# A change to a kernel

A Trainium2 kernel in raw Bass. Each change is traced through the code before it is run; then its result is given, and at the end why.

## The inputs

From the reference program:

~~~python
D_MODEL = 1024
BATCH = 1
SEQ = 256
DEPTH = 2
DEC_BATCH = 8
DEC_SEQ = 8
PAST_LEN = 1024
PAGE_SIZE = 128
N_A = DEPTH // 2
N_B = DEPTH - N_A
GLA_HEADS = 4
GLA_DK = D_MODEL // 2
GLA_DV = D_MODEL
GLA_DKH = GLA_DK // GLA_HEADS
GLA_DVH = GLA_DV // GLA_HEADS
GLA_GATE_RANK = 16
GLA_GATE_TAU = 16.0
GLA_CHUNK = 64
GLA_IN = 2 * GLA_DK + 2 * GLA_DV + GLA_GATE_RANK
FOX_HEADS = 8
FOX_HD = D_MODEL // FOX_HEADS
FOX_DIM = FOX_HEADS * FOX_HD
FOX_BLOCK_Q = 128
FOX_BF_MIN = 2.0
FOX_BF_MAX = 12.0
KV_OUT = 2 * FOX_DIM + FOX_HEADS
N_EXPERTS = 64
TOP_K = 8
N_GROUPS = 8
TOPK_GROUPS = 4
D_EXPERT = 256
D_SHARED = 256
ROUTED_SCALE = 2.5
EXPERT_BLOCK = 128
DEEPNORM_ALPHA = (2 * DEPTH) ** 0.25
DEEPNORM_BETA = (8 * DEPTH) ** -0.25
LN_EPS = 1e-5
RMS_EPS = 1e-6
kernel_name = 'yoco_gla_fox_moe_decoder_step'
~~~

The reference program's inputs, by name, type and shape:

~~~text
x_prompt: float32 [1, 256, 1024]
x_sample: float32 [8, 8, 1024]
c_prompt: float32 [1, 1024]
c_sample: float32 [8, 1024]
state_gla: float32 [1, 8, 4, 128, 256]
cache_k: float32 [80, 128, 8, 128]
cache_v: float32 [80, 128, 8, 128]
cache_logf: float32 [80, 128, 8]
page_table: int32 [8, 8]
gla_w_in: float32 [1, 1024, 3088]
gla_w_a2: float32 [1, 16, 512]
gla_b_a: float32 [1, 512]
gla_norm_g: float32 [1, 256]
gla_w_o: float32 [1, 1024, 1024]
kv_w_mod: float32 [1024, 2048]
kv_b_mod: float32 [2048]
kv_w: float32 [1024, 2056]
fox_b_f: float32 [8]
fox_w_q: float32 [1, 1024, 1024]
fox_w_o: float32 [1, 1024, 1024]
ada_w: float32 [2, 1024, 6144]
ada_b: float32 [2, 6144]
ln_g: float32 [2, 2, 1024]
ln_b: float32 [2, 2, 1024]
router_w: float32 [2, 1024, 64]
router_bias: float32 [2, 64]
exp_w_gate: float32 [2, 64, 1024, 256]
exp_w_up: float32 [2, 64, 1024, 256]
exp_w_down: float32 [2, 64, 256, 1024]
sh_w_gate: float32 [2, 1024, 256]
sh_w_up: float32 [2, 1024, 256]
sh_w_down: float32 [2, 256, 1024]
~~~

## The kernel

This version passes the check below. Parts that the changes do not touch are left out, as marked.

~~~python
from contextlib import ExitStack
import concourse.bass as bass
import numpy as np
from concourse import mybir
F32 = mybir.dt.float32
I32 = mybir.dt.int32
ALU = mybir.AluOpType
ACT = mybir.ActivationFunctionType
AX = mybir.AxisListType.X
ds = bass.ds
P = 128
D = 1024
KT = D // P
SEQ, DB, DT = 256, 8, 8
# ... lines 15 to 18 left out
TILES = [(0, 128), (128, 128), (256, 64)]
ST = 2
GH, GK, GV, RANK, CHUNK = 4, 128, 256, 16, 64
GD = GH * GK
TAU = 16.0
FH, HD = 8, 128
# ... lines 25 to 39 left out
ADA_N = 28
W_IN_N = 3072
FIRST_ADA = 4
ADA_DIRECT = 4
GLA_FIRST = 4
ADA_AFTER = [2] * GLA_FIRST
# ... lines 46 to 52 left out
class BankRing:
    def __init__(self, sem, name, banks, jobs, fixed={}):
        self.banks, self.at, self.so_far = banks, {}, {}
# ... lines 56 to 65 left out
    def bank(self, job):
        return self.banks[self.at[job][1]]
# ... lines 68 to 71 left out
    def wait_full(self, eng, job):
        n, k = self.at[job]
        eng.wait_ge(self.full[k], n + 1)
    def is_full(self, job):
        return self.full[self.at[job][1]]
    def is_free(self, job):
        return self.free[self.at[job][1]]
    def wait_freed(self, eng, job):
        n, k = self.at[job]
        eng.wait_ge(self.free[k], n + 1)
# ... lines 82 to 85 left out
class Steps:
    def __init__(self, eng, sem):
        self.eng, self.sem, self.base, self.n = eng, sem, 0, 0
    def do(self, ins):
        ins.then_inc(self.sem, 1)
        self.n += 1
    def settle(self):
        self.eng.wait_ge(self.sem, self.base + self.n)
    def run(self, ins):
        self.do(ins)
        self.settle()
# ... lines 97 to 144 left out
def hybrid_trunk_step(nc, W, O):
    ctx = ExitStack()
    sems = {}
    def sem(name):
        if name not in sems:
            sems[name] = ctx.enter_context(nc.semaphore(name))
        return sems[name]
# ... lines 152 to 157 left out
    with ctx:
# ... lines 159 to 170 left out
        mgate = sb("mgate", [P, 2, D])
        ln = sb("ln", [P, 2, D])
        work = sb("work", [P, 12200])
        ident = sb("ident", [P, P])
        ones = sb("ones", [P, P])
        upto = sb("upto", [P, P])
        before = sb("before", [P, P])
        upto64 = sb("upto64", [P, P])
        after64 = sb("after64", [P, P])
        upto8 = sb("upto8", [64, 64])
        after8 = sb("after8", [64, 64])
        group64 = sb("group64", [P, 2])
        group8 = sb("group8", [64, 8])
# ... lines 184 to 193 left out
        w_small = sb("w_small", [P, KT, 64])
        w_a2 = sb("w_a2", [RANK, GD])
# ... lines 196 to 208 left out
        psum = [ctx.enter_context(nc.psum_tensor(f"bank{i}", [P, 512], F32)) for i in range(8)]
# ... lines 210 to 222 left out
        gs = carve(3 * D, 3, D)
        la = carve(3 * GD, 3, GD)
        qz_all = carve(GH * 576)
        decay = psum[4][:, 0:GH * DB]
        qz64 = qz_all[:, 0:GH * 384].rearrange("p (h n) -> p h n", h=GH)
        qz8 = qz_all[:, :].rearrange("p (h n) -> p h n", h=GH)
        s_in = carve(2 * D, 2, D)
        row_of = s_in[:, 0, 0:4 * P].rearrange("p (i n) -> p i n", i=4)
# ... lines 231 to 237 stand in the diff
        e_cum = mshift[:, 0, 0:GD]
        e_end = mshift[:, 0, GD:2 * GD]
        kd = mshift[:, 1, 0:GD]
        qdT = mshift[:, 1, GD:2 * GD].rearrange("p (h t) -> p h t", h=GH)
        kdT = mgate[:, 0, 0:GD].rearrange("p (h t) -> p h t", h=GH)
        kem = [mgate[:, 0, GD:2 * GD], kd]
        z_neg = mgate[:, 1, GD:2 * GD]
        v = u
        cursor[0] = 0
        ysh = carve(3 * D, 3, D)
# ... lines 248 to 268 left out
        small = flat_s[:, 6 * 3 * NE:6 * 3 * NE + 128]
# ... lines 270 to 298 left out
        lf = carve(3 * FH, 3, FH)
# ... lines 300 to 311 left out
        def tile_rows(t):
            return TILES[t][1]
# ... lines 314 to 323 left out
        events = {
# ... lines 325 to 328 left out
            + ["ps_full", "p_turned", "po_full"] * (2 * FH - 3) + ["p_turned", "po_full"] * 2 + ["po_full"] + moe_pe,
            "act_event": ["c_silu", "cT_ready", "alrT_ready"] + ["z_log_ready"] * 3
# ... lines 331 to 337 stand in the diff
            + ["kem_ready"] + sum([["kem_ready"] * (b < DB - 1) + ["sup_ready"] + ["ada_added"] * sample_ada(b)
                                   for b in range(DB)], []) + moe_dve + ["lf_neg_ready", "lf_ready", "f_ready", "fT_ready"]
# ... lines 340 to 347 left out
        def wait(eng, event, n):
            eng.wait_ge(sem(owner_of[event]), counts[event][n - 1])
# ... lines 350 to 372 left out
        turn = BankRing(sem, "turn", [3, 4], turn_jobs)
        alone = [n for n in range(ADA_N) if not FIRST_ADA <= n < FIRST_ADA + sum(ADA_AFTER)]
        adas = BankRing(sem, "ada", [2, 6], range(ADA_N), {n: 0 for n in alone})
# ... lines 376 to 381 left out
        def plan():
            ada = 0
# ... lines 384 to 425 left out
        def weights_landed(eng, key):
            unit, fills, _ = wr.items[key]
# ... lines 428 to 466 left out
        def lin_pieces(job, t):
            bank = psum[lin.bank(job)]
# ... lines 469 to 480 left out
        def _(sp):
# ... lines 482 to 499 left out
            def load_shared(l):
                stage = f"moe{l}"
                turn.wait_full(sp, (stage, 1, 1))
# ... lines 503 to 505 left out
                for dst, w in ((sh_gate, W["sh_w_gate"]), (sh_up, W["sh_w_up"])):
                    sp.dma_start(dst, w[l].rearrange("(p c) n -> p c n", c=KT)).then_inc(sem("shared_loaded"), 16)
# ... lines 508 to 576 left out
        def _(pool):
            run = Steps(pool, sem("pool_step"))
            def triangle(out, compare, base, pattern, cm, fill=0.0):
                run.run(pool.affine_select(out=out, in_=out, pattern=pattern, compare_op=compare, fill=fill,
                                           base=base, channel_multiplier=cm))
            run.do(pool.memset(cT[:, :, :], 0.0))
            run.do(pool.memset(ident[:, :], 1.0))
            run.settle()
# ... lines 585 to 610 stand in the diff
                triangle(blocks, ALU.is_ge, 0, [[-w, size], [0, w]], 1)
                triangle(blocks, ALU.is_ge, w - 1, [[w, size], [0, w]], -1)
            triangle(upto64[:, :], ALU.is_ge, 0, [[1, P]], -1)
            triangle(upto8[:, :], ALU.is_ge, 0, [[1, 64]], -1)
            triangle(after64[:, :], ALU.is_ge, -1, [[-1, P]], 1)
            triangle(after8[:, :], ALU.is_ge, -1, [[-1, 64]], 1)
            for m, w in ((group64, 64), (group8, 8)):
                size = m.shape[1]
# ... lines 619 to 628 stand in the diff
            run.do(pool.iota(pair0[:, :].bitcast(I32), pattern=[[-TOPK, TOK]], base=NOBODY, channel_multiplier=0))
            run.do(pool.iota(nth[:, :].bitcast(I32), pattern=[[1, TOPK]], base=1, channel_multiplier=0))
            run.run(pool.memset(half_id[:, :], 0.0))
            triangle(half_id[:, :], ALU.is_ge, 63, [[0, 1]], -1, 1.0)
            run.do(pool.iota(ov_code[:, :].bitcast(I32), pattern=[[-1, (BLOCKS - 1) * NE]], base=1000 - NE,
                             channel_multiplier=0))
            run.settle()
# ... lines 636 to 639 left out
            pool.nop().then_inc(sem_const, 1)
            def store_ada(n):
                wait(pool, "ada_added", n + 1)
# ... lines 643 to 691 left out
            def overflow(l):
# ... lines 693 to 716 left out
                pool.nop().then_inc(sem("pairs_stored"), 1)
# ... lines 718 to 726 left out
            pool.nop().then_inc(sem("fox_cleared"), 1)
# ... lines 728 to 740 left out
            def fetch(b, s):
                for i in range(4):
                    row = bias_d[ds((s * 4 + i) * DB + b, 1), :]
                    pool.dma_start(key_bias[s][32 * i:32 * i + DT, :], row.to_broadcast([DT, CTX])).then_inc(sem(f"fetched{s}"), 16)
# ... lines 745 to 764 left out
        def _(act):
            run = Steps(act, sem("act_step"))
            small = sem("small_loaded")
            row = lambda ap, n: dram(ap, ap.offset, [[0, P], [1, n]])
            act.dma_start(ln[0:1, 0, :], W["c_prompt"]).then_inc(sem("c_loaded"), 16)
# ... lines 770 to 780 stand in the diff
                mod_wait(act, c + 1)
                at = c // 2 * 32 * D
                act.dma_start(dst[:, 0, :], dram(mod_d, at, [[0, P], [1, D]])).then_inc(landed, 16)
                act.dma_start(dst[0:DB * DT, 1, :], dram(mod_d, at + D, [[D, DB], [0, DT], [1, D]]))\
# ... lines 785 to 788 left out
            def load_gate(n):
                l, sub = divmod(n, 2)
                load_mod(n, mgate, "gate_" + "am"[sub], l, sem("gate_loaded"))
                load_norm(l, sub)
            def load_norm(l, sub):
                for i, w in enumerate((W["ln_g"], W["ln_b"])):
                    act.dma_start(ln[:, i, :], row(w[l, sub], D)).then_inc(sem("gate_loaded"), 16)
            def turned_tile(stage, t):
                t0, r = TILES[t]
                for half in range(2):
                    job = (stage, t, half)
                    turn.wait_full(act, job)
                    act.copy(uT[:, 4 * half:4 * half + 4, t0:t0 + r],
                             psum[turn.bank(job)][:, :].rearrange("p (c n) -> p c n", c=4)[:, :, 0:r])\
                       .then_inc(turn.is_free(job), 1)
# ... lines 804 to 806 left out
            def std_tile(n, t):
                r = tile_rows(t)
# ... lines 809 to 814 left out
            act.wait_ge(sem("c_loaded"), 32)
            act.activation(ln[0:9, 1, :], ln[0:9, 0, :], ACT.Silu).then_inc(signal("c_silu"), 1)
# ... lines 817 to 822 stand in the diff
               .then_inc(turn.is_free(("lf",)), 1)
            act.dma_start(b_a[:, :], row(W["gla_b_a"], GD)).then_inc(small, 16)
            act.dma_start(norm_g[:, :], row(W["gla_norm_g"], GV)).then_inc(small, 16)
            act.dma_start(b_f[:, :], row(W["fox_b_f"], FH)).then_inc(small, 16)
            act.dma_start(pages[:, :], W["page_table"].rearrange("(o b) n -> o (b n)", o=1)).then_inc(small, 16)
            for n in range(2):
                lin.wait_full(act, ("suf", n))
                act.copy(mgate[0:64, 1, n * 512:(n + 1) * 512], psum[lin.bank(("suf", n))][0:64, :])\
                   .then_inc(lin.is_free(("suf", n)), 1)
            lin.wait_drained(act, ("suf", 1))
            act.dma_start(bias_d[:, 0:PAST], mgate[0:64, 1, :]).then_inc(sem("bias_stored"), 16)
# ... lines 834 to 845 left out
            for j in range(GLA_FIRST):
# ... lines 847 to 858 left out
                if j == 0:
                    wait(act, "alr_full", 1)
                    act.copy(alrT[:, :], psum[7][0:RANK, 0:TOK]).then_inc(signal("alrT_ready"), 1)
# ... lines 862 to 880 stand in the diff
                wait(act, "dec_full", t + 1)
                act.activation(e_cum[0:r, :], psum[0][0:r, :], ACT.Exp)
                act.activation(kd[0:r, :], psum[0][0:r, :], ACT.Exp, scale=-1.0).then_inc(signal("e_ready"), 1)
# ... lines 884 to 889 stand in the diff
                run.do(act.copy(qdT[:, :, 0:r], bank3[:, :, 0:r]))
# ... lines 891 to 893 left out
                else:
                    act.wait_ge(sem("qz_cleared"), 1)
                    diag = qz8.rearrange("p h (g s) -> p h g s", s=72)[:, :, :, 0:8]
                    src = bank3[:, :, 0:64].rearrange("p h (g j) -> p h g j", g=8)
                run.settle()
                act.copy(diag, src).then_inc(signal("qdT_ready"), 1)
                if t == ST:
                    for n in range(ST):
                        gate_out(n)
                    for b in range(DB):
# ... lines 904 to 919 stand in the diff
                                         ACT.Square, accum_out=stat[0:r, h:h + 1])
                    run.run(ins)
                act.activation(stat[0:r, 48:52], stat[0:r, 0:4], ACT.Sqrt, scale=1.0 / GV, bias=eps[0:r, 1:2])\
# ... lines 923 to 936 stand in the diff
                def store_u(t):
                    t0, r = TILES[t]
                    u_ready(act, stage, t)
                    act.dma_start(u_d[2 * t0:2 * (t0 + r), :].rearrange("(p a) n -> p a n", a=2),
# ... lines 941 to 1012 left out
            def load_over_weights(l, j):
                col = act.value_load(ov_idx[0:1, ds(j, 1)], min_val=0, max_val=1023)
                with act.If(col < 512):
                    e = act.value_load(ov_e[0:1, ds(j, 1)], min_val=0, max_val=NE - 1)
                    act.dma_start(ring[:, 3:6, :].rearrange("p a n -> p (a n)"),
                                  W["exp_w"][l, ds(e, 1)].rearrange("o p n -> p (o n)")).then_inc(sem(f"over_w{l}"), 16)
# ... lines 1019 to 1032 left out
            def load_pairs(l):
                act.wait_ge(sem("pairs_stored"), l + 1)
                for n in range(6):
                    t, half = divmod(n, 2)
                    t0, r = TILES[t]
# ... lines 1038 to 1050 left out
            for (j, t), slot in KV_SLOTS:
# ... lines 1052 to 1056 left out
                t0, r = TILES[t]
# ... lines 1058 to 1061 left out
                else:
                    if slot >= 4:
                        n_before = (slot - 4) // 4 + 1
                        act.wait_ge(sem(f"kv_out{slot % 4}"), 16 * n_before)
                        if slot - 4 < 6:
                            turn.wait_full(act, ("kT",) + KV_SLOTS[slot - 4][0])
# ... lines 1068 to 1079 left out
            for t in range(2):
                act.dma_start(O["logf_prompt"][0, t * P:(t + 1) * P, :], lf[:, t, :]).then_inc(sem("v_stored"), 16)
            act.dma_start(O["logf_sample"].rearrange("b t h -> (b t) h"), lf[0:64, 2, :]).then_inc(sem("v_stored"), 16)
# ... lines 1083 to 1107 left out
            load_mod(2, mgate, "gate_a", 1, sem("gate_loaded"))
            act.dma_start(w_small[:, :, :], W["router_w"][1].rearrange("(p c) n -> p c n", c=KT))\
               .then_inc(sem("router_loaded"), 16)
            act.dma_start(r_bias[:, :], row(W["router_bias"][1], NE)).then_inc(sem("router_loaded"), 16)
# ... lines 1112 to 1143 left out
            for b in range(DB):
                act.dma_start(u[b * DT:(b + 1) * DT, ST, :].rearrange("p (k n) -> p k n", n=HD),
                              dram(og_d, b * 2 * P * HD, [[HD, DT], [32 * HD, FH], [1, HD]])).then_inc(sem("og_loaded"), 16)
# ... lines 1147 to 1163 left out
        def _(dve):
# ... lines 1165 to 1168 left out
            def add_ada(n):
# ... lines 1170 to 1178 left out
                dve.nop().then_inc(signal("ada_added"), 1)
            def take_rows(n):
# ... lines 1181 to 1185 left out
                dve.nop().then_inc(sem("row_taken"), 1)
# ... lines 1187 to 1195 left out
            def fold_norm(n, mod, side_of):
                r = P if side_of == 0 else DB * DT
                scale, shift = mscale[0:r, side_of, :], mshift[0:r, side_of, :]
                dve.wait_ge(sem("gate_loaded"), 16 * 4 * (n + 1))
                dve.wait_ge(sem("mod_loaded"), 16 * 4 * mod)
                spare = u[0:r, side_of, :]
                run.run(stt(spare, scale, 1.0, ln[0:r, 1, :], ALU.add, ALU.mult))
                run.do(tt(shift, shift, spare, ALU.add))
                run.run(stt(scale, scale, 1.0, ln[0:r, 0, :], ALU.add, ALU.mult))
# ... lines 1205 to 1212 left out
            def scaled_tile(n, t, out, m, ready):
# ... lines 1214 to 1218 left out
                run.settle()
                return stt(out, out, moment[0:r, t, 3:4], m[1], ALU.mult, ALU.add)
            def modulated_tile(n, t):
                r = tile_rows(t)
                scaled_tile(n, t, u[0:r, t, :], (side(mscale, t), side(mshift, t)), True).then_inc(sem("u_ready"), 1)
            def normed_tile(n, t, last=False):
                r = tile_rows(t)
# ... lines 1226 to 1234 stand in the diff
                        cols = slice(j * 512, (j + 1) * 512)
                        job = (name, j, t)
                        lin.wait_full(dve, job)
                        for part, src in lin_pieces(job, t):
                            ins = stt(u[0:r, t, cols][:, part], side(mgate, t)[:, cols][:, part], 1.0, src,
                                      ALU.add, ALU.mult)
                        ins.then_inc(lin.is_free(job), 1)
# ... lines 1242 to 1247 stand in the diff
                dve.wait_ge(sem("ln_done"), 3 * n + 3)
            dve.wait_ge(sem("consts_ready"), 1)
            for n in range(FIRST_ADA):
# ... lines 1251 to 1253 left out
            take_rows(FIRST_ADA - 1)
            dve.wait_ge(sem("x_loaded"), 48)
            modulate(0)
            def log_decay(t):
                r = tile_rows(t)
                wait(dve, "z_full", t + 1)
                z = la[0:r, t, :]
                run.run(tt(z, psum[7][0:r, :], b_a[0:r, :], ALU.add))
                stt(z_neg[0:r, :], z, -1.0, z, ALU.mult, ALU.min).then_inc(signal("z_neg_ready"), 1)
                wait(dve, "z_log_ready", t + 1)
                run.run(stt(z, z, 0.0, z_neg[0:r, :], ALU.min, ALU.subtract))
                ts(z, z, 1.0 / TAU, None, ALU.mult).then_inc(signal("la_ready"), 1)
            dve.wait_ge(sem("small_loaded"), 16 * SMALL_LOADS)
            dve.wait_ge(sem("consts_ready"), 2)
            dve.wait_ge(sem("bias_stored"), 16)
            ada_left = iter(range(FIRST_ADA, ADA_N))
# ... lines 1270 to 1277 stand in the diff
                dve.wait_ge(sem("o_normed"), t + 1)
                tt(u[0:r, t, :], u[0:r, t, :], gs[0:r, t, :], ALU.mult).then_inc(sem("u_ready"), 1)
            wait(dve, "la_ready", 3)
            for t in range(3):
                r = tile_rows(t)
                mask, _, _, groups = state_of(t)
# ... lines 1284 to 1294 left out
                tt(att[0:r, :, 0:r], psum[3][0:r, :].rearrange("p (h n) -> p h n", h=GH)[:, :, 0:r],
                   mask[0:r, 0:r].unsqueeze(1).to_broadcast([r, GH, r]), ALU.mult).then_inc(signal("att_ready"), 1)
                add_ada(next(ada_left))
                def state_step(new, old, g, bank=0):
                    for h in range(GH):
                        part = slice(h * GV, (h + 1) * GV)
                        upd = psum[bank + h // 2][:, (h % 2) * GV:(h % 2 + 1) * GV]
                        if old is None:
                            run.do(dve.tensor_copy(new[:, part], upd))
                        else:
                            run.do(stt(new[:, part], old[:, part], egT[:, h, g:g + 1], upd, ALU.mult, ALU.add))
                    run.settle()
                if t < ST:
                    for g in range(2):
# ... lines 1309 to 1311 left out
                        dve.nop().then_inc(signal("prompt_state_ready"), 1)
                        add_ada(next(ada_left))
                else:
                    def own_keys(b):
                        if b >= 2:
                            wait(dve, "upd_full", 3 + b)
                        ts(kem[b % 2][0:r, :], k[0:r, t, :], group8[:, b:b + 1], None, ALU.mult)\
                            .then_inc(signal("kem_ready"), 1)
                    own_keys(0)
                    for b in range(DB):
# ... lines 1322 to 1331 stand in the diff
                        if b in (2, 4):
                            gate_tile(b // 2 - 1)
                wait(dve, "rms_ready", t + 1)
                run.run(dve.reciprocal(stat[0:r, 4:8], stat[0:r, 48:52]))
                for h in range(GH):
                    run.do(stt(u[0:r, t, h * GV:(h + 1) * GV], psum[6 + h // 2][0:r, (h % 2) * GV:(h % 2 + 1) * GV],
                               stat[0:r, 4 + h:5 + h], norm_g[0:r, :], ALU.mult, ALU.mult))
                run.settle()
                dve.nop().then_inc(sem("o_normed"), 1)
# ... lines 1341 to 1393 left out
            def moe_front(l):
# ... lines 1395 to 1401 left out
                turn.wait_full(dve, job)
                index_rows(run, slice(0, NE), psum[turn.bank(job)][:, 0:NE])
                dve.nop().then_inc(turn.is_free(job), 1)
                dve.nop().then_inc(signal("index_ready"), 1)
# ... lines 1406 to 1437 left out
            def spread_weights():
# ... lines 1439 to 1443 left out
                dve.nop().then_inc(signal("diag_ready"), 1)
            def experts(l):
# ... lines 1446 to 1489 left out
                for e in range(15, 60):
# ... lines 1491 to 1495 left out
                    elif e == 17:
                        weigh(l)
                        dve.nop().then_inc(signal("weighed"), 1)
# ... lines 1499 to 1502 left out
                    elif e == 44:
                        dve.nop().then_inc(signal("over_listed"), 1)
                    elif e in (50, 51) and l == 0:
                        fold_norm(1, 2, e - 50)
                    elif e > 56:
                        if e == 57:
                            dve.wait_ge(sem("gate_loaded"), 16 * 4 * (2 * l + 2))
                            wait(dve, "sh_out", 3 * l + 3)
                        keep(e - 57)
                for e in range(60, 64):
                    one(e, e % 3, fetch=(e < 61), turn_next=(e < 63))
                    if e == NE - 2:
                        wait(dve, "over_turned", l + 1)
                        index_rows(run, slice(NE, BLOCKS * NE), psum[6][:, 0:(BLOCKS - 1) * NE])
                        dve.nop().then_inc(signal("over_placed"), 1)
# ... lines 1518 to 1569 left out
            turn.wait_full(dve, ("kv", 2, 1))
            modulate(3)
            for j in range(2):
                for t in range(3):
                    t0, r = TILES[t]
                    job = ("kT", j, t)
                    turn.wait_full(dve, job)
                    src = psum[turn.bank(job)][:, :].rearrange("p (h n) -> p h n", h=4)[:, :, 0:r]
                    dst = kTp[:, 4 * j:4 * j + 4, t0:t0 + r] if t < ST else kTs[:, 4 * j:4 * j + 4, :]
                    dve.tensor_copy(dst, src).then_inc(turn.is_free(job), 1)
            turn.wait_drained(dve, ("kT", 1, 2))
# ... lines 1581 to 1588 left out
            stt(lf_t[:, :, :], lf[:, :, :], -1.0, lf[:, :, :], ALU.mult, ALU.min).then_inc(signal("lf_neg_ready"), 1)
            wait(dve, "lf_log_ready", 1)
            stt(lf[:, :, :], lf[:, :, :], 0.0, lf_t[:, :, :], ALU.min, ALU.subtract).then_inc(signal("lf_ready"), 1)
# ... lines 1592 to 1597 left out
            dve.nop().then_inc(signal("f_ready"), 1)
            wait(dve, "fT_full", 1)
            dve.tensor_copy(fT, psum[7][0:FH, 0:SEQ]).then_inc(signal("fT_ready"), 1)
            dve.wait_ge(sem("consts_ready"), 2)
# ... lines 1602 to 1609 left out
            for n in range(2 * FH):
# ... lines 1611 to 1614 left out
                s, bank = p_sc[:, n % 4, :], psum[n % 4]
# ... lines 1616 to 1628 left out
            def prepare(b, s):
                run.do(dve.tensor_copy(qz[:, s, :, 0:DT], qT[:, 4 * s:4 * s + 4, ds(b * DT + SEQ, DT)]))
                dve.tensor_copy(kn[:, s, :, :], kTs[:, 4 * s:4 * s + 4, ds(b * DT, DT)]).then_inc(sem("kn_ready"), 1)
# ... lines 1632 to 1690 left out
            for _ in range(2):
                dve.nop().then_inc(sem("u_ready"), 1)
            dve.wait_ge(sem("og_loaded"), 16 * DB)
            dve.nop().then_inc(sem("u_ready"), 1)
# ... lines 1695 to 1700 left out
        def _(pe):
            mm = pe.matmul
            def turn_tile(stage, t):
                r = tile_rows(t)
                u_ready(pe, stage, t)
                for half in range(2):
                    job = (stage, t, half)
                    turn.wait_free(pe, job)
# ... lines 1709 to 1712 left out
                    ins.then_inc(turn.is_full(job), 1)
            def turn_stage(stage):
                for t in range(3):
                    turn_tile(stage, t)
                turn.wait_drained(pe, (stage, 2, 1))
            def product(job, t, unit):
                t0, r = TILES[t]
# ... lines 1720 to 1724 left out
                ins.then_inc(lin.is_full(job), 1)
# ... lines 1726 to 1734 left out
            def ada(n):
                unit = weights_landed(pe, ("ada", n))
                adas.wait_free(pe, n)
                for c in range(KT):
                    for i in range(4):
                        ins = mm(psum[adas.bank(n)][32 * i:32 * i + 32, 0:P], cT[:, c, :],
                                 ring_pair(unit)[:, c, i * P:(i + 1) * P], start=(c == 0), stop=(c == KT - 1),
                                 tile_position=(0, 32 * i), skip_group_check=True)
                ins.then_inc(adas.is_full(n), 1)
            pe.wait_ge(sem("consts_ready"), 1)
            wait(pe, "c_silu", 1)
            for c in range(KT):
                ins = pe.transpose(psum[7][:, c * 16:c * 16 + 9], ln[0:9, 1, c:D:KT], ident[0:9, 0:9])
            ins.then_inc(signal("c_turned"), 1)
            wait(pe, "cT_ready", 1)
            def spread_rows(n):
                wait(pe, "ada_added", n + 1)
                if n:
                    pe.wait_ge(sem("row_taken"), n)
                for i in range(4):
                    cols = slice(i * P, (i + 1) * P)
                    mm(psum[6][:, cols], row_of[:, i, :], ada_out[:, n % 4, :], start=True, stop=True)
# ... lines 1757 to 1778 stand in the diff
                    first = (PAGES - 1 - page) * P + n * 512
                    ins = mm(psum[lin.bank(("suf", n))][0:64, 0:width], lf_pages[:, 0, page * 64:(page + 1) * 64],
# ... lines 1781 to 1786 stand in the diff
                linear("w_in", j)
                if j == 0:
                    pe.wait_ge(sem("small_loaded"), 16 * SMALL_LOADS)
                    for c in range(KT):
# ... lines 1791 to 1811 stand in the diff
                mm(psum[1][0:r, :], after[0:r, 0:r], la[0:r, t, :], start=True, stop=True)
                for h in range(GH):
                    ins = mm(decay[:, h * groups:(h + 1) * groups], la[0:r, t, h * GK:(h + 1) * GK], group[0:r, :],
# ... lines 1815 to 1818 left out
                for h in range(GH):
                    ins = pe.transpose(psum[3][:, h * P:h * P + r], q[0:r, t, h * GK:(h + 1) * GK], ident[0:r, 0:r])
# ... lines 1821 to 1831 left out
                for h in range(GH):
                    ins = mm(psum[3][0:r, h * P:h * P + r], kdT[:, h, 0:r], qdT[:, h, 0:r], start=True, stop=True)
                ins.then_inc(signal("att_full"), 1)
                ada(next(ada_left))
                wait(pe, "att_ready", t + 1)
                wait(pe, "ke_ready", t + 1)
                def o_part(h, lhsT, rhs, start=False, stop=False):
                    return mm(psum[6 + h // 2][0:r, (h % 2) * GV:(h % 2 + 1) * GV], lhsT, rhs,
# ... lines 1840 to 1845 stand in the diff
                    for g in range(2):
                        c = 2 * t + g
                        if c:
                            wait(pe, "prompt_state_ready", c)
                            for h in range(GH):
                                ins = o_part(h, qz64[:, h, g * P:(g + 1) * P], s_p[:, h * GV:(h + 1) * GV], stop=(g == 1))
# ... lines 1852 to 1854 left out
                        for h in range(GH):
                            ins = update(h, k[rows, t, h * GK:(h + 1) * GK], v[rows, t, h * GV:(h + 1) * GV])
                        ins.then_inc(signal("upd_full"), 1)
                        ada(next(ada_left))
                    gate_product(GLA_FIRST + 1, t)
                    ada(next(ada_left))
# ... lines 1861 to 1869 stand in the diff
                        if b >= 2:
                            wait(pe, "sup_ready", b - 1)
                        for h in range(GH):
                            ins = update(h, kem[b % 2][0:64, h * GK:(h + 1) * GK], v[0:64, t, h * GV:(h + 1) * GV],
                                         bank=3 * (b % 2))
# ... lines 1875 to 1880 left out
            wait(pe, "sup_ready", DB)
            lin.wait_drained(pe, ("w_in", GLA_FIRST + 1, 2))
            units = [weights_landed(pe, ("gla_wo", j)) for j in range(2)]
            def output(t):
                turn.wait_drained(pe, ("gla_o", t, 1))
                for j in range(2):
                    product(("gla_wo", j, t), t, units[j])
            turn_tile("gla_o", 0)
            turn_tile("gla_o", 1)
            output(0)
            turn_tile("gla_o", 2)
            output(1)
            output(2)
            def moe_front(l):
                stage = f"moe{l}"
                pe.wait_ge(sem("router_loaded"), 16 * (2 + 3 * l))
                def route(t):
                    t0, r = TILES[t]
                    turn.wait_drained(pe, (stage, t, 1))
# ... lines 1900 to 1924 left out
                turn.wait_free(pe, job)
                pe.transpose(psum[turn.bank(job)][:, 0:NE], tab2.rearrange("e h r -> e (h r)"), ident[0:NE, 0:NE])\
                    .then_inc(turn.is_full(job), 1)
            def shared_part(l, step, t):
                t0, r = TILES[t]
# ... lines 1930 to 1967 left out
            def turn_hidden(s, event):
                pe.transpose(psum[s][:, 2 * P:3 * P], hs[:, s, :], ident[:, :]).then_inc(event, 1)
# ... lines 1970 to 2046 left out
            def combine(l):
# ... lines 2048 to 2050 left out
                for t in range(3):
# ... lines 2052 to 2054 left out
                    for half in range(2):
# ... lines 2056 to 2063 left out
                        ins.then_inc(lin.is_full(job) if half else sem("pairs_half"), 1)
# ... lines 2065 to 2075 left out
            def turn_new_keys(j, t):
# ... lines 2077 to 2080 left out
                turn.wait_free(pe, job)
# ... lines 2082 to 2084 left out
                ins.then_inc(turn.is_full(job), 1)
# ... lines 2086 to 2097 left out
            mm(psum[7][0:64, 64:64 + FH], upto8[:, :], lf[0:64, 2, :], start=True, stop=True).then_inc(signal("f_full"), 1)
# ... lines 2099 to 2102 left out
            for h in range(FH):
# ... lines 2104 to 2110 left out
                ins.then_inc(lin.is_full(job), 1)
# ... lines 2112 to 2114 left out
            turn.wait_drained(pe, ("kT", 1, 2))
            def prompt_scores(n):
                h, qt = divmod(n, 2)
                nk = P * (qt + 1)
                bank = psum[n % 4]
# ... lines 2120 to 2122 left out
                mm(bank[:, 0:nk], selneg[:, h, :], fT[:, 0:nk], start=False, stop=True).then_inc(signal("ps_full"), 1)
# ... lines 2124 to 2169 left out
            def turn_probs(g):
# ... lines 2171 to 2178 left out
                pe.transpose(psum[7][0:DT, 0:P], sc[:, PAST:CTX], ident[:, :]).then_inc(sem("pt_full"), 1)
# ... lines 2180 to 2232 left out
~~~

## The check

Each version is built for the chip and then run in the instruction-level simulator with its race detector on. The run must end, and the outputs must be finite and agree with the reference within bounds. A version can fail by a data race, a semaphore race, a deadlock, NaN or inf, wrong values, a read of memory that it has not written, or a refusal by the build. The simulator fills memory that was never written with NaN and refuses most reads of bytes that still belong to an earlier tile. The race detector takes semaphore waits and drains, with what follows from them, as order. Queue order serves between TensorE's matmuls and transposes, except in the row-tile case below; on another engine it does not order a compute instruction's write after an earlier compute instruction's read, whatever the distance. It also counts as data races, when nothing orders them, two engines on one PSUM bank and 32-partition quadrant, reads included; two matmuls from different row tiles of one tiling mode into one bank and quadrant; and two Pool instructions in which different Q7 cores both read or both write the same 16 partitions, the cores being counted from each operand's start partition. A wait on an engine's compute instruction covers its earlier compute instructions. Most reads of SBUF or PSUM bytes last written under another tensor's name are refused, padding included.

## Change 1, to the kernel above

~~~diff
--- before.py
+++ after.py
@@ -231,7 +231,8 @@
         rows_of = s_in[:, 0, 4 * P:4 * P + 4 * 64].rearrange("p (i b j) -> p i b j", i=4, b=DB)
         lf_pages = la
         later = gs[:, 0, :]
-        s_out = ln
+        pair_of = lambda tile: tile[:, 0:2, :].rearrange("p t n -> p (t n)")
+        state = [s_in[:, 0, :], s_in[:, 1, :], mgate[:, 1, :], ln[:, 0, :], ln[:, 1, :], pair_of(la), pair_of(q), pair_of(k)]
         s_p = mscale[:, 0, :]
         att = mscale[:, 1, 0:GD].rearrange("p (h t) -> p h t", h=GH)
         egT = mscale[:, 1, GD:GD + 32].rearrange("p (h g) -> p h g", h=GH)
@@ -331,7 +332,8 @@
             + ["e_ready", "e_end_ready", "qdT_ready", "rms_ready"] * 3 + moe_act + ["lf_log_ready"] + ["p_exp_ready"] * 2
             + ["p_exp_ready", "p_T_ready"] * (2 * FH - 2) + ["p_T_ready"] * 2 + moe_act,
             "dve_event": ["ada_added"] * (FIRST_ADA + ADA_AFTER[0])
-            + sum([["ada_added"] * ADA_AFTER[j] + ["z_neg_ready", "la_ready"] for j in (1, 2, 3)], [])
+            + ["z_neg_ready", "la_ready"]
+            + sum([["ada_added"] * ADA_AFTER[j] + ["z_neg_ready", "la_ready"] * (j < 3) for j in (1, 2, 3)], [])
             + (["qd_ready", "kd_ready", "ke_ready", "kdT_ready", "ada_added", "att_ready", "ada_added"]
                + ["prompt_state_ready", "ada_added"] * 2 + ["ada_added"]) * 2
             + ["qd_ready", "kd_ready", "ke_ready", "kdT_ready", "ada_added", "att_ready", "ada_added"]
@@ -585,26 +587,33 @@
             triangle(ident[:, :], ALU.is_equal, 0, [[-1, P]], 1)
             sem_const = sem("consts_ready")
             pool.nop().then_inc(sem_const, 1)
+            for m, value in ((later, 1.0), (row_of, 0.0), (rows_of, 0.0)):
+                run.do(pool.memset(m, value))
+            run.settle()
+            for i in range(4):
+                run.do(pool.memset(row_of[32 * i:32 * i + 1, i, :], 1.0))
+                run.do(pool.memset(rows_of[32 * i:32 * i + 32, i, :, :], 1.0))
+            run.settle()
+            for i in range(4):
+                triangle(rows_of[32 * i:32 * i + 32, i, :, :], ALU.is_equal, -1, [[-1, DB], [0, DT]], 1)
+            triangle(later[:, 7 * P:], ALU.is_ge, -1, [[-1, P]], 1)
+            pool.nop().then_inc(sem("rows_placed"), 1)
             pool.wait_ge(sem("page_col_loaded"), 16)
             pool.indirect_dma_start(
                 out=mgate[0:DB * PAGES, 0, :], out_offset=None,
                 in_=W["cache_logf"].rearrange("n r h -> n (r h)"),
                 in_offset=bass.IndirectOffsetOnAxis(ap=page_col[:, 0:1], axis=0)).then_inc(sem("lf_loaded"), 16)
-            pool.wait_ge(sem("lf_loaded"), 16)
-            for m in (upto, before, upto64, after64, upto8, after8, later, ones, group64, group8):
+            for m in (upto, before, upto64, after64, upto8, after8, ones, group64, group8):
                 run.do(pool.memset(m[:, :], 1.0))
             run.do(pool.memset(causal[:, :], 0.0))
             run.do(pool.memset(eps[:, 0:1], LN_EPS))
             run.do(pool.memset(eps[:, 1:2], RMS_EPS))
             run.do(pool.memset(causal8[:, :], 0.0))
-            run.do(pool.memset(row_of, 0.0))
-            run.do(pool.memset(rows_of, 0.0))
             run.do(pool.memset(tri8[:, :, :], 1.0))
             run.do(pool.memset(qz_all[:, :], 0.0))
             run.settle()
             triangle(upto[:, :], ALU.is_ge, 0, [[1, P]], -1)
             triangle(before[:, :], ALU.is_ge, -1, [[1, P]], -1)
-            triangle(later[:, 7 * P:], ALU.is_ge, -1, [[-1, P]], 1)
             for m, w in ((after64, 64), (upto64, 64), (after8, 8), (upto8, 8)):
                 size = m.shape[1] // w
                 blocks = m[:, :].rearrange("p (b c) -> p b c", c=w)
@@ -619,10 +628,6 @@
                 triangle(m[:, :], ALU.is_ge, 0, [[-w, size]], 1)
                 triangle(m[:, :], ALU.is_ge, w - 1, [[w, size]], -1)
             triangle(causal[:, :], ALU.is_ge, 0, [[-1, P]], 1, NEG)
-            for i in range(4):
-                run.do(pool.memset(row_of[32 * i:32 * i + 1, i, :], 1.0))
-                run.run(pool.memset(rows_of[32 * i:32 * i + 32, i, :, :], 1.0))
-                triangle(rows_of[32 * i:32 * i + 32, i, :, :], ALU.is_equal, -1, [[-1, DB], [0, DT]], 1)
             for i in range(4):
                 triangle(causal8[32 * i:32 * i + 32, :], ALU.is_ge, 0, [[-1, DT]], 1, NEG)
             triangle(tri8[:, :, :], ALU.is_ge, -1, [[1, 8], [-1, 8]], 0)
@@ -770,11 +775,6 @@
             act.dma_start(ln[1:9, 0, :], W["c_sample"]).then_inc(sem("c_loaded"), 16)
             act.dma_start(page_col[:, :], W["page_table"].rearrange("b (n o) -> (b n) o", o=1))\
                .then_inc(sem("page_col_loaded"), 16)
-            for t in range(2):
-                act.dma_start(x[:, t, :], W["x_prompt"][0, t * P:(t + 1) * P, :]).then_inc(sem("x_loaded"), 16)
-            act.dma_start(x[0:64, 2, :], W["x_sample"].rearrange("b t d -> (b t) d")).then_inc(sem("x_loaded"), 16)
-            act.dma_start(w_small[:, :, 0:RANK], W["gla_w_in_rest"][0].rearrange("p (c n) -> p c n", c=KT)).then_inc(small, 16)
-            act.dma_start(w_a2[:, :], W["gla_w_a2"][0]).then_inc(small, 16)
             def load_mod(n, dst, name, l, landed):
                 c = MOD_CHUNK[(name, l)]
                 mod_wait(act, c)
@@ -817,6 +817,11 @@
             wait(act, "c_turned", 1)
             act.copy(cT[:, :, 0:9], psum[7][:, 0:KT * 16].rearrange("p (c n) -> p c n", c=KT)[:, :, 0:9])\
                .then_inc(signal("cT_ready"), 1)
+            for t in range(2):
+                act.dma_start(x[:, t, :], W["x_prompt"][0, t * P:(t + 1) * P, :]).then_inc(sem("x_loaded"), 16)
+            act.dma_start(x[0:64, 2, :], W["x_sample"].rearrange("b t d -> (b t) d")).then_inc(sem("x_loaded"), 16)
+            act.dma_start(w_small[:, :, 0:RANK], W["gla_w_in_rest"][0].rearrange("p (c n) -> p c n", c=KT)).then_inc(small, 16)
+            act.dma_start(w_a2[:, :], W["gla_w_a2"][0]).then_inc(small, 16)
             turn.wait_full(act, ("lf",))
             act.copy(lf_pages[:, 0, :].rearrange("p (j h b) -> p h b j", j=PAGES, h=FH),
                      psum[turn.bank(("lf",))][:, :].rearrange("p (h b j) -> p h b j", h=FH, b=DB))\
@@ -862,19 +867,15 @@
                     act.dma_start(w_small[:, :, :], W["router_w"][0].rearrange("(p c) n -> p c n", c=KT))\
                        .then_inc(sem("router_loaded"), 16)
                     act.dma_start(r_bias[:, :], row(W["router_bias"][0], NE)).then_inc(sem("router_loaded"), 16)
-                if 1 <= j <= 3:
-                    r = tile_rows(j - 1)
-                    wait(act, "z_neg_ready", j)
+                if j < 3:
+                    r = tile_rows(j)
+                    wait(act, "z_neg_ready", j + 1)
                     run.run(act.activation(z_neg[0:r, :], z_neg[0:r, :], ACT.Exp))
                     act.activation(z_neg[0:r, :], z_neg[0:r, :], ACT.Ln, bias=ones[0:r, 0:1])\
                        .then_inc(signal("z_log_ready"), 1)
             def load_state(b):
-                if b >= 2:
-                    wait(act, "sup_ready", b - 1)
-                act.dma_start(s_in[:, b % 2, :].rearrange("p (h e) -> p h e", h=GH),
-                              W["state_gla"][0, b].rearrange("h d e -> d h e")).then_inc(sem(f"state_loaded{b % 2}"), 16)
-            for b in range(2):
-                load_state(b)
+                act.dma_start(state[b].rearrange("p (h e) -> p h e", h=GH),
+                              W["state_gla"][0, b].rearrange("h d e -> d h e")).then_inc(sem(f"state_loaded{b}"), 16)
             for t in range(3):
                 r = tile_rows(t)
                 groups = state_of(t)[3]
@@ -884,6 +885,10 @@
                 act.activation(e_end[0:r, :], psum[1][0:r, :], ACT.Exp)
                 act.activation(egT[:, :, 0:groups], decay[:, 0:GH * groups].rearrange("p (h g) -> p h g", h=GH),
                                ACT.Exp).then_inc(signal("e_end_ready"), 1)
+                if t == 0:
+                    wait(act, "la_ready", 3)
+                    for b in range(5):
+                        load_state(b)
                 w_in_out(GLA_FIRST, t)
                 wait(act, "qdT_full", t + 1)
                 bank3 = psum[3][:, :].rearrange("p (h n) -> p h n", h=GH)
@@ -904,16 +909,16 @@
                         if b == 1:
                             w_in_out(GLA_FIRST + 1, t)
                             gate_out(t)
-                        if b + 2 < DB:
-                            load_state(b + 2)
                         wait(act, "sup_ready", b + 1)
                         act.dma_start(O["gla_sample"][0, b].rearrange("h d e -> d h e"),
-                                      s_out[:, b % 2, :].rearrange("p (h e) -> p h e", h=GH))\
-                           .then_inc(sem(f"state_stored{b % 2}"), 16)
+                                      state[b].rearrange("p (h e) -> p h e", h=GH))\
+                           .then_inc(sem(f"state_stored{b}"), 16)
                 if t == 1:
                     wait(act, "prompt_state_ready", 4)
                     act.dma_start(O["gla_prompt"][0, 0].rearrange("h d e -> d h e"),
                                   s_p.rearrange("p (h e) -> p h e", h=GH)).then_inc(sem("gla_stored"), 16)
+                    for b in range(5, DB):
+                        load_state(b)
                 wait(act, "o_full", t + 1)
                 for h in range(GH):
                     ins = act.activation(e_cum[0:r, 0:GV], psum[6 + h // 2][0:r, (h % 2) * GV:(h % 2 + 1) * GV],
@@ -923,14 +928,16 @@
                    .then_inc(signal("rms_ready"), 1)
                 if t < ST:
                     w_in_out(GLA_FIRST + 1, t)
-            for b in range(2):
-                act.wait_ge(sem(f"state_stored{b}"), 64)
-            act.wait_ge(sem("gla_stored"), 16)
             turned_tile("gla_o", 0)
             turned_tile("gla_o", 1)
             u_ready(act, "gla_o", 2)
+            for b in (2, 3, 4):
+                act.wait_ge(sem(f"state_stored{b}"), 16)
+            act.wait_ge(sem("gla_stored"), 16)
             load_gate(0)
             load_modulation(1, 0, "m")
+            for b in (0, 1, 5, 6, 7):
+                act.wait_ge(sem(f"state_stored{b}"), 16)
             turned_tile("gla_o", 2)
             def moe_front(l):
                 stage = f"moe{l}"
@@ -1226,9 +1233,7 @@
                 scaled_tile(n, t, x[0:r, t, :], (ln[0:r, 0, :], ln[0:r, 1, :]), True if last else None)\
                     .then_inc(sem("ln_done"), 1)
             def residual(n, name, mod):
-                turn.wait_full(dve, (("gla_o", "fox_o")[n // 2], 1, 1))
-                for side_of in range(2):
-                    fold_norm(n, mod, side_of)
+                dve.wait_ge(sem("gate_loaded"), 16 * 4 * (n + 1))
                 for t in range(3):
                     r = tile_rows(t)
                     for j in range(2):
@@ -1242,6 +1247,10 @@
                     lin.wait_drained(dve, (name, 1, t))
                     run.run(stt(x[0:r, t, :], x[0:r, t, :], ALPHA, u[0:r, t, :], ALU.mult, ALU.add))
                     moments_tile(n, t)
+                    if t == 0:
+                        turn.wait_full(dve, (("gla_o", "fox_o")[n // 2], 1, 1))
+                        for side_of in range(2):
+                            fold_norm(n, mod, side_of)
                     modulated_tile(n, t)
                 for t in range(3):
                     normed_tile(n, t)
@@ -1270,8 +1279,8 @@
             for j in range(GLA_FIRST):
                 for _ in range(ADA_AFTER[j]):
                     add_ada(next(ada_left))
-                if 1 <= j <= 3:
-                    log_decay(j - 1)
+                if j < 3:
+                    log_decay(j)
             def gate_tile(t):
                 r = tile_rows(t)
                 dve.wait_ge(sem("gs_ready"), t + 1)
@@ -1322,10 +1331,7 @@
                         if b + 1 < DB:
                             own_keys(b + 1)
                         wait(dve, "upd_full", 5 + b)
-                        dve.wait_ge(sem(f"state_loaded{b % 2}"), 16 * (b // 2 + 1))
-                        if b >= 2:
-                            dve.wait_ge(sem(f"state_stored{b % 2}"), 16 * (b // 2))
-                        state_step(s_out[:, b % 2, :], s_in[:, b % 2, :], b, bank=3 * (b % 2))
+                        state_step(state[b], state[b], b, bank=3 * (b % 2))
                         dve.nop().then_inc(signal("sup_ready"), 1)
                         if sample_ada(b):
                             add_ada(next(ada_left))
@@ -1757,22 +1763,7 @@
                     ins = mm(psum[7][0:DB * DT, cols], rows_of[:, i, :, :].rearrange("p b j -> p (b j)"),
                              ada_out[:, n % 4, :], start=True, stop=True)
                 ins.then_inc(sem("row_full"), 1)
-            ada(0)
-            pe.wait_ge(sem("lf_loaded"), 16)
-            for h in range(FH):
-                ins = pe.transpose(psum[turn.bank(("lf",))][:, h * 64:(h + 1) * 64], mgate[0:64, 0, h:D:FH],
-                                   ident[0:64, 0:64])
-            ins.then_inc(turn.is_full(("lf",)), 1)
-            ada(1)
-            pe.wait_ge(sem("consts_ready"), 2)
-            for n in range(2, FIRST_ADA):
-                spread_rows(n - 2)
-                ada(n)
-            spread_rows(FIRST_ADA - 2)
-            turn.wait_freed(pe, ("lf",))
-            for n in range(2):
-                if n:
-                    spread_rows(FIRST_ADA - 1)
+            def suffix(n):
                 lin.wait_free(pe, ("suf", n))
                 for page in range(PAGES - 1, 4 * n - 1, -1):
                     width = min(512, (page + 1) * P - n * 512)
@@ -1781,6 +1772,24 @@
                              later[:, first:first + width], start=(page == PAGES - 1), stop=(page == 4 * n),
                              skip_group_check=True)
                 ins.then_inc(lin.is_full(("suf", n)), 1)
+            ada(0)
+            ada(1)
+            pe.wait_ge(sem("rows_placed"), 1)
+            spread_rows(0)
+            pe.wait_ge(sem("lf_loaded"), 16)
+            for h in range(FH):
+                ins = pe.transpose(psum[turn.bank(("lf",))][:, h * 64:(h + 1) * 64], mgate[0:64, 0, h:D:FH],
+                                   ident[0:64, 0:64])
+            ins.then_inc(turn.is_full(("lf",)), 1)
+            ada(2)
+            spread_rows(1)
+            turn.wait_freed(pe, ("lf",))
+            suffix(0)
+            ada(3)
+            spread_rows(2)
+            spread_rows(3)
+            suffix(1)
+            pe.wait_ge(sem("consts_ready"), 2)
             turn_stage("gla")
             ada_left = iter(range(FIRST_ADA, ADA_N))
             for j in range(GLA_FIRST):
@@ -1791,21 +1800,21 @@
                         ins = mm(psum[7][0:RANK, 0:TOK], w_small[:, c, 0:RANK], uT[:, c, :],
                                  start=(c == 0), stop=(c == KT - 1))
                     ins.then_inc(signal("alr_full"), 1)
-                if 1 <= j <= 3:
-                    t0, r = TILES[j - 1]
+                for _ in range(ADA_AFTER[j]):
+                    ada(next(ada_left))
+                if j < 3:
+                    t0, r = TILES[j]
                     wait(pe, "alrT_ready", 1)
-                    if j > 1:
-                        wait(pe, "z_neg_ready", j - 1)
+                    if j:
+                        wait(pe, "z_neg_ready", j)
                     mm(psum[7][0:r, :], alrT[:, t0:t0 + r], w_a2[:, :], start=True, stop=True)\
                         .then_inc(signal("z_full"), 1)
-                for _ in range(ADA_AFTER[j]):
-                    ada(next(ada_left))
             def gate_product(j, t):
                 product(("w_in", j, t), t, weights_landed(pe, ("w_in", j)))
             lin.wait_drained(pe, ("w_in", GLA_FIRST - 1, 2))
             for t, (t0, r) in enumerate(TILES):
                 mask, after, group, groups = state_of(t)
-                wait(pe, "la_ready", 3 if t == 0 else t + 1)
+                wait(pe, "la_ready", t + 1)
                 if t:
                     wait(pe, "prompt_state_ready", 2 * t)
                 mm(psum[0][0:r, :], mask[0:r, 0:r], la[0:r, t, :], start=True, stop=True)
@@ -1840,6 +1849,8 @@
                               start=start and h % 2 == 0, stop=stop, skip_group_check=True)
                 def update(h, lhsT, rhs, bank=0):
                     return mm(psum[bank + h // 2][:, (h % 2) * GV:(h % 2 + 1) * GV], lhsT, rhs, start=True, stop=True)
+                if t == 0:
+                    wait(pe, "la_ready", 3)
                 for h in range(GH):
                     o_part(h, att[0:r, h, 0:r], v[0:r, t, h * GV:(h + 1) * GV], start=True)
                 if t < ST:
@@ -1861,9 +1872,9 @@
                 else:
                     for b in range(DB):
                         wait(pe, "kem_ready", b + 1)
-                        pe.wait_ge(sem(f"state_loaded{b % 2}"), 16 * (b // 2 + 1))
+                        pe.wait_ge(sem(f"state_loaded{b}"), 16)
                         for h in range(GH):
-                            ins = o_part(h, qz8[:, h, b * 64:(b + 1) * 64], s_in[:, b % 2, h * GV:(h + 1) * GV],
+                            ins = o_part(h, qz8[:, h, b * 64:(b + 1) * 64], state[b][:, h * GV:(h + 1) * GV],
                                          stop=(b == DB - 1))
                         if b == DB - 1:
                             ins.then_inc(signal("o_full"), 1)
~~~

### Trace

1. The hunks, in order.
- Aliases: `s_out = ln` goes. `state` lists s_in 0 and 1, mgate 1, ln 0 and 1, and tiles 0-1 of la, q and k.
- Events: the `z_neg_ready, la_ready` pairs move to j = 0, 1, 2.
- Pool: `later`, `row_of` and `rows_of` are built early under `rows_placed`. The wait on `lf_loaded` goes, and the old copies go.
- Act start: the x, w_small and w_a2 loads move after `cT_ready`.
- Act j loop: Exp/Ln one turn earlier. `load_state` loses its wait and gets one semaphore per state.
- Act t loop: states 0-4 load at t = 0, states 5-7 at t = 1. The store waits are split around `load_gate(0)`.
- DVE: `fold_norm` moves into tile 0 of `residual`, `log_decay(j)` comes earlier, and the state update is in place.
- PE: the prologue is reordered, z follows the adas, `la_ready` becomes t + 1, and a new `la_ready` 3 stands before `o_part`.

2. Shapes of `state`. `pair_of(la)` takes [:, 0:2, :] of [P, 3, 512], so 1024 contiguous columns. s_in, mgate and ln planes are 1024 too. `(h e)` with h = 4 gives e = 256, as GV. q and k are indexed `[.., t, h * GK:..]`; their carve lines are left out, but the indexing fits width 512. No SBUF is added.

3. Event counts. DVE does 4 adas, then j = 0: adas 4 and 5, z_neg, la; j = 1: 6 and 7, then the pair; j = 2: 8 and 9, then the pair; j = 3: 10 and 11 only. The new list gives 4 + 2, a pair, then 2 + pair, 2 + pair, 2. Equal. Act keeps alrT_ready before three z_log_ready; PE keeps alr_full before z_full.

4. Pool's early block. Could different Q7 cores meet on one group? The full memsets start at partition 0 and are settled. Then, for i, `row_of[32 * i:..]` is written by core 0 and `rows_of[32 * i:32 * i + 32]` by cores 0 and 1, counted from 32i. Both use core 0 on partitions 32i..32i+15, and different i use disjoint partitions. `run.settle()` precedes the triangles, and each of those is `run.run`. `rows_placed` follows the settled work, and PE waits for it before `spread_rows(0)` and before `suffix`, which reads `later`.

5. Removed Pool wait. Who needs `lf_loaded`? The transposes of mgate[0:64, 0], and PE has `pe.wait_ge(sem("lf_loaded"), 16)` before them. Pool's following memsets name other buffers. That closes.

6. PE prologue against DVE. PE: ada 0, ada 1, spread 0, lf, ada 2, spread 1, suffix 0, ada 3, spread 2, spread 3, suffix 1. The DVE lines between the adds are left out in part; `take_rows(FIRST_ADA - 1)` after the loop implies take n-1 after add n. Then spread 0 needs ada_added 1. spread 1 needs ada_added 2 and row_taken 1, the latter after add 1. spread 2 needs add 2 and take 1, spread 3 needs add 3 and take 2. Each has its producer earlier, with no cycle. `suffix(0)` comes after `turn.wait_freed` for the la copy. Ring order of ada 0-3 and suf 0-1 stays.

7. Bank 7 reuse: does the alr product overwrite rows DVE has yet to take? `turn_stage("gla")` waits for u_ready, from `modulate(0)`, after `take_rows(3)`. Closed.

8. Constants. PE formerly waited `consts_ready` 2 before any spread; now it waits after `suffix(1)`. Readers of ones, upto, groups and masks: Act's Ln bias `ones` follows `z_neg_ready`, which follows DVE's `consts_ready` 2; the masks on PE follow the new wait. `eps[:, 0:1]` may be read by `std_tile` for n = 0. The old chain PE wait, row_full, take_rows, moments, Act ordered that read, and this chain no longer does. The body of `std_tile` (809-814) and Act's lines 834-845, where a `consts_ready` wait could stand, are left out. This stays an open risk, not a finding.

9. The j loop. j = 0: PE does linear, alr, ada 4, ada 5, waits alrT_ready, then z into bank 7. Act copies alrT and waits z_neg_ready 1; DVE adds 4 and 5, takes z_full 1, signals. For j = 1, PE waits z_neg_ready 1, after the settled read of bank 7. z_neg is rewritten by DVE only after its settled subtract. No cycle. DVE writes la 0 at j = 0: lf_pages there was read by suffix, and `bias_stored` is waited on first. w_a2 and w_small are behind `small_loaded`.

10. t = 0 with la_ready 1. Banks 0 and 1 follow `lin.wait_drained`. Act then writes e_cum and egT in mshift and mscale, last read by modulate, before la_ready 1. Banks 6 and 7 in `o_part`: z of tile 2 in bank 7 is covered by la_ready 3. But la_ready 3 now precedes adds 10 and 11, one of which uses bank 6. Is that open? PE waits `att_ready` 1 earlier, signalled by DVE after those adds. Closed.

11. State loads 0-4, behind Act's la_ready 3. s_in 0 held row_of, whose matmuls end before row_taken 4, before la_ready. mgate 1 held the suffix rows, stored before DVE passed `bias_stored`, and z_neg, whose last read is before la_ready 3. ln held c rows, turned by PE long before. kdT and kem[0] lie in mgate 0, apart from state 2.

12. State loads 5-7, behind `prompt_state_ready` 4. PE reads la 0-1 for decay, q 0-1 for transposes and k 0-1 for updates before the fourth upd_full, which DVE waits on. DVE's own reads of those tiles lie earlier as well. Tile 2 of each is outside 0:2.

13. In-place update. PE waits `state_loaded{b}`, does `o_part` on state[b], then the update. DVE waits `upd_full` 5 + b, which covers the earlier read and carries the load's order, so the removed DVE wait is replaced. For b = 0, 4 and 7 the same chain holds, with one load per semaphore. Act stores after `sup_ready` b + 1.

14. Stores and reuse. `load_gate(0)` writes mgate and ln, after stored 2, 3, 4. kem[0] in mgate 0 was read before the last sup_ready, and `u_ready(act, "gla_o", 2)` follows. States 0, 1, 5, 6, 7 are stored before Act's third turned tile. PE's `output(2)` needs that tile drained, and the printed MoE loads wait for turns later on PE.

15. Residual. DVE writes u 0 after `lin.wait_full`, later on PE than the turn of tile 0. fold's spare in u 0 follows the settled x update; spare in u 1 follows `turn.wait_full` of (1, 1), before tile 1 is produced. Each fold ends with `run.run`, so modulate's write of u 0 is ordered. `gate_loaded` now stands before the mgate reads. In gla, both turns precede output(0), so the later wait adds no cycle.

16. Weighing. The riskiest new access is the in-place write of state[b], closed by `wait(dve, "upd_full", 5 + b)`. The one unclosed place is eps in step 8, whose deciding lines are left out. On the printed lines every order holds, so the forecast is a pass.

Verdict before the run: it passes the check (chance of passing: 70 in 100).

### Result

The version failed with a data race.

~~~text
RaceCondition: Serialization hazard (Pool instruction with Q7 core 2 reading SBUF partitions 32-47 then Pool instruction with Q7 core 0 reading SBUF partitions 32-47): the earlier instruction completes at semaphore $142 >= 16 and engine Pool has only waited for $142 >= 0 when the current instruction issues; two Q7 cores both reading, or both writing, the same 16 SBUF partitions at the same time can corrupt data and hang the Pool engine (seen on trn2 hardware). Make the Pool engine wait for the earlier instruction's completion before it issues the current one.
Earlier instruction:
I-997 :  PL DMACopy out=[dt.float32@mgate_set:[[2048, 64], [1, 1024]]] in=[dt.float32@in_cache_logf_set:[[1024, 80], [1, 1024]], dt.int32@page_col_set:[[1, 64], [1, 1]], R[Pool_last_index_995]] queue=qPoolDynamic mode=Copy oob_is_err=True cce_op=AluOpType.bypass single_packet=False ant_dge_precooked=False  update:S[lf_loaded]+=16
Current instruction:
I-1058 :  PL TensorScalarAffineSelect out=[dt.float32@causal8_set+256:[[8, 32], [1, 8]]] in=[R[Pool_val_-246811958_1059], dt.float32@causal8_set+256:[[8, 32], [1, 8]]] base=0 pattern=[[-1, 8]] channel_multiplier=1 compare_op=AluOpType.is_ge fill_value=nan  update:S[pool_step]++1
~~~

## Trying a fix

The earlier instruction, I-997, is the gather into `mgate`. It reads `page_col` on 64 partitions from partition 0, so Q7 core 2 reads 32-47. The current one, I-1058, is the `causal8` triangle for i = 1: offset 256 is 32 rows of 8, so its core 0 reads 32-47. Removing `pool.wait_ge(sem("lf_loaded"), 16)` left Pool at $142 >= 0; the triangles settle only `pool_step`, which does not cover the gather. Step 5 asked only who needs the gathered data. A repair can make Pool wait for 16 before the first start partition other than 0. The printed memsets and triangles before `causal8` start at partition 0 and keep each core on its own group. The early `row_of` and `rows_of` block settles before the gather, so one wait before the `causal8` loop suffices.

~~~diff
--- before.py
+++ after.py
@@ -629,4 +629,5 @@
                 triangle(m[:, :], ALU.is_ge, w - 1, [[w, size]], -1)
             triangle(causal[:, :], ALU.is_ge, 0, [[-1, P]], 1, NEG)
+            pool.wait_ge(sem("lf_loaded"), 16)
             for i in range(4):
                 triangle(causal8[32 * i:32 * i + 32, :], ALU.is_ge, 0, [[-1, DT]], 1, NEG)
~~~

The wait gives Pool the full count of the gather before any `causal8` triangle, so cores 0 and 1 cannot meet its cores 2 and 3. The gather depends only on `page_col_loaded`, so no cycle arises, and no buffer or event count changes. `consts_ready` 2 now follows the gather again, as it did before the change. The main remaining risk is the read of `eps` from step 8, which may lack order and which this first fault could have hidden. Chance of passing: 72 in 100.

The patched version passed the check.

The pass confirms that a wait for the gather before `causal8` closes the reported race, and that the check finds no second fault behind it; the patched version was not run on a chip. The patch cures the fault by putting the removed wait back at a later place, and leaves the rest of the change's reordering as it was: the memsets and the triangles up to `causal` may still overlap the gather, while `causal8` and what follows may not. No other printed place needs mending.

## Why change 1 failed

The rule that decides is in the check's text: two Pool instructions with no order between them may not have different Q7 cores both reading, or both writing, the same 16 partitions, with cores counted from each operand's start partition. The Trainium skill's GPSIMD page supports the missing order: consecutive Pool instructions are no barrier between Q7 cores. Before the change, the wait right after the gather supplied it. A chip is exposed too: the message reports corruption or a hang of Pool seen on trn2.

The trace in hindsight. Step 5 went wrong. It found the reader of the data in mgate and closed with "Pool's following memsets name other buffers". That assumed a Pool wait protects only the bytes delivered. Step 4 applied the core rule to `row_of` and `rows_of`, but not to the gather that follows them.

The printed diff keeps the `causal8` loop behind the gather as context lines. Setting its start partitions beside the gather's 64 offset partitions, with no wait on `lf_loaded` left in the printed Pool lines between them, shows the clash.

Step 8's open risk about `eps` was not the reported fault. The patched version has the same PE order, adds no wait on Act or PE, and passed the simulator; that does not show which line orders the read, and it settles nothing about a chip. Step 16 repeated the error of step 5: it named `eps` as the one unclosed place and said that on the printed lines every order holds.

To carry over. When a wait on a Pool-issued DMA is removed or moved, check the later Pool instructions as well as the readers of the data: an operand whose start partition differs from that of the DMA's offsets has another Q7 core map, and its reads can clash with the DMA's own offset reads, even in unrelated buffers. The same comparison holds for any two Pool compute instructions with no order between them, reads against reads and writes against writes.
